# A change to a kernel

A Trainium2 kernel in raw Bass. Each change is traced through the code before it is run; then its result is given, and at the end why.

## The inputs

From the reference program:

~~~python
D_MODEL = 1024
BATCH = 1
SEQ = 128
DEPTH = 2
DEC_BATCH = 1
DEC_SEQ = 512
PAST_LEN = 256
GRID_W = 64
GLA_HEADS = 4
GLA_DV = D_MODEL // 8
GLA_DK = GLA_DV // 2
GLA_RANK = 16
GLA_TAU = 16.0
GLA_CHUNK = 32
GMLP_CHUNK = 128
GMLP_CH = 128
GMLP_GROUPS = (D_MODEL // 2) // GMLP_CH
ATTN_HEADS = 8
ATTN_KV_HEADS = 2
ATTN_HEAD_DIM = 64
ATTN_GROUP = ATTN_HEADS // ATTN_KV_HEADS
WINDOW = 128
ATTN_BLOCK = 128
ROPE_BASE = 10000.0
BRANCH_W = D_MODEL // 2
N_BRANCH = 3
N_GROUPS = 4
EXPERTS_PER_GROUP = 4
N_EXPERTS = N_GROUPS * EXPERTS_PER_GROUP
TOP_K_IN_GROUP = 2
EXPERT_FF = D_MODEL // 4
LN_EPS = 1e-5
IN_WIDTHS = (GLA_HEADS * GLA_DK, GLA_HEADS * GLA_DK, GLA_HEADS * GLA_DV, GLA_HEADS * GLA_DV,
             GLA_RANK, GLA_RANK, 2 * GMLP_GROUPS * GMLP_CH,
             ATTN_HEADS * ATTN_HEAD_DIM, ATTN_KV_HEADS * ATTN_HEAD_DIM, ATTN_KV_HEADS * ATTN_HEAD_DIM,
             N_BRANCH * D_MODEL)
IN_COLS = sum(IN_WIDTHS)
F32 = jnp.float32
~~~

The reference program's inputs, by name, type and shape:

~~~text
x_prompt: float32 [1, 128, 1024]
x_sample: float32 [1, 512, 1024]
state_gla: float32 [1, 2, 2, 4, 64, 128]
cache_k: float32 [1, 2, 256, 2, 64]
cache_v: float32 [1, 2, 256, 2, 64]
c: float32 [1, 1024]
c_ctx: float32 [1024]
ada_w: float32 [2, 1024, 6144]
ada_b: float32 [2, 6144]
w_in: float32 [2, 1024, 6432]
gla_gate_w: float32 [2, 2, 16, 256]
gla_gate_b: float32 [2, 2, 256]
gla_norm_g: float32 [2, 512]
gmlp_ln_g: float32 [2, 512]
gmlp_ln_b: float32 [2, 512]
gmlp_ws: float32 [2, 4, 128, 128]
gmlp_bs: float32 [2, 4, 128]
attn_sink: float32 [2, 8]
w_branch: float32 [2, 3, 512, 1024]
w_out: float32 [2, 1024, 1024]
ln1_g: float32 [2, 1024]
ln1_b: float32 [2, 1024]
ln2_g: float32 [2, 1024]
ln2_b: float32 [2, 1024]
router_group_w: float32 [2, 1024, 4]
router_group_b: float32 [2, 4]
router_expert_w: float32 [2, 1024, 16]
router_expert_b: float32 [2, 16]
expert_w_gate: float32 [2, 16, 1024, 256]
expert_w_up: float32 [2, 16, 1024, 256]
expert_w_down: float32 [2, 16, 256, 1024]
~~~

## The kernel

This version passes the check below. Parts that the changes do not touch are left out, as marked.

~~~python
from contextlib import ExitStack
import numpy as np
import concourse.bass as bass
from concourse import mybir
F32, I32, BF16 = mybir.dt.float32, mybir.dt.int32, mybir.dt.bfloat16
ALU, ACT, AXL = mybir.AluOpType, mybir.ActivationFunctionType, mybir.AxisListType
P = 128
D = 1024
KD = D // P
DEPTH = 2
T = 5
TOK = T * P
HALF = TOK // 2
CTX = 256
GRID_W = 64
GLA_H, DK, DV, RANK = 4, 64, 128, 16
PAIRS = GLA_H // 2
GLA_TAU = 16.0
HEADS, KV_HEADS, HD = 8, 2, 64
# ... lines 20 to 26 left out
TILES = 26
BIG = 1e30
C_AQ, C_AK, C_AV, C_AG, C_LR, C_U, C_V, C_CQ, C_CK, C_MG = 0, 256, 512, 1024, 1536, 1568, 2080, 2592, 3104, 3360
V_COND, V_NEXT, V_ADA, V_NORM, V_GB, V_ROWS = 0, 16, 32, 80, 84, 88
UNITS = T * HEADS
MOD_FIRST, MOD_ALL = 8, 24
RING = 6
BLK = 2048
# ... lines 35 to 42 stand in the diff
    jobs, blocks = [], []
    def job(eng, *key):
        jobs.append((key, eng))
    def block(name, last):
        blocks.append((name, last))
# ... lines 48 to 58 left out
    for c in range(4):
        job("D", "z", c)
        name, col = ("vtok", C_V) if c < 2 else ("av", C_AV)
# ... lines 62 to 85 left out
    for c in range(5):
        if c < 4:
            job("A", "ktok", c)
        if c:
            job("D", "kv", c - 1)
    for p in range(PAIRS):
        for t in range(T + 1):
            if t < T:
                job("D", "gs", p, t)
                if rot_beside(p, t) is not None:
# ... lines 96 to 110 stand in the diff
                if q % 2 == 0:
                    block(("mg", half, n, q // 2), ("gate", half, n, q + 1))
                    block(("wb", half, n, q // 2), ("proj", half, n, q + 1))
                job("A", "gate", half, n, q)
                job("D", "proj", half, n, q)
                b = mod_beside(12 * half + 4 * n + q)
# ... lines 117 to 145 left out
    moved = {}
# ... lines 147 to 150 left out
        moved[key] = (eng, count[eng])
    assert len(blocks) % RING == 0
    return jobs, number, moved, blocks, moe_block
JOBS, NUMBER, MOVED, BLOCKS, MOE_BLOCK = build_tables()
# ... lines 155 to 161 stand in the diff
    _at += _width
CONST_W = _at
def const_tile():
    c = np.zeros((P, CONST_W), np.float32)
    r, q = np.arange(P)[:, None], np.arange(P)[None, :]
    def put(name, values):
        at, width = CONST[name]
        c[:, at:at + width] = values
    put("ident", r == q)
# ... lines 171 to 177 stand in the diff
        for i in range(quarter):
            swap[base + quarter + i, base + i] = -1.0
            swap[base + i, base + quarter + i] = 1.0
    put("swap", swap)
    freq = np.power(np.float32(10000.0), -np.arange(quarter, dtype=np.float32) / np.float32(quarter)).astype(np.float32)
    tok = np.arange(4 * P)
    row, col = (tok // GRID_W).astype(np.float32), (tok % GRID_W).astype(np.float32)
# ... lines 185 to 199 left out
def build_program(nc, A):
    with ExitStack() as ctx:
        def sb(name, width, dt=F32, parts=P):
            return ctx.enter_context(nc.sbuf_tensor(name, [parts, width], dt))
        per_layer = []
        def sem(name):
            per_layer.append(ctx.enter_context(nc.semaphore(name)))
            return per_layer[-1]
        const = sb("const", CONST_W)
        hT = sb("hT", KD * TOK)
        ring = sb("ring", RING * BLK)
        br = sb("br", 12 * TOK)
        mg = sb("mg", KD * TOK)
        xr = sb("xr", T * D)
        ar = sb("ar", 11904)
        vst = sb("vst", P)
# ... lines 216 to 222 stand in the diff
        sink = sb("sink", 2 * HEADS)
        rw = sb("rw", KD * LOGITS)
        rb = sb("rb", LOGITS)
# ... lines 226 to 232 stand in the diff
        ident = cst("ident")
        eps = cst("eps")
        h3 = hT[:, :].rearrange("p (k t) -> p k t", k=KD)
        br3 = br[:, :].rearrange("p (k t) -> p k t", k=12)
        mg3 = mg[:, :].rearrange("p (k t) -> p k t", k=KD)
        x3 = xr[:, :].rearrange("p (t d) -> p t d", t=T)
        av = xr[:, 0:2560].rearrange("p (t c) -> p t c", t=T)
# ... lines 240 to 242 left out
        late_rows = [xr[0:2, D * i:D * (i + 1)] for i in range(3)] + [small[0:2, :]]
        lng = br[:, 5120:5632]
# ... lines 245 to 253 stand in the diff
        ktok = [ar[:, 4480 + 640 * i:5120 + 640 * i] for i in range(2)]
        kvt = ar[:, 5760:7040].rearrange("p (t c) -> p t c", t=T)
        kT = ar[:, 7040:8320].rearrange("p (g t) -> p g t", g=KV_HEADS)
        kcT = ar[:, 8320:8832].rearrange("p (g t) -> p g t", g=KV_HEADS)
        ckn = ar[:, 8832:9088].rearrange("p (a c) -> p a c", a=2)
        cvn = ar[:, 9088:9344].rearrange("p (a c) -> p a c", a=2)
        lr = ar[:, 9344:9984]
# ... lines 261 to 270 left out
        R = {}
        at = 8448
        for name, width in (("lg", T * LOGITS), ("ge", 20), ("G", 20), ("gx", 20), ("gm", 5), ("gs", 5), ("gp", 5),
                            ("es", 20), ("e2", 20), ("E1", 20), ("E2", 20), ("m1", 5), ("m2", 5), ("dq", 5),
                            ("w1", 5), ("w2", 5), ("big", 80), ("M1", 80), ("M2", 80), ("M", 80), ("rk", 96),
                            ("cmp", 80), ("nt", 16), ("end", 16), ("base", 16), ("pos", 10), ("ex", TILES + 1),
                            ("exc", TILES * NE), ("pairs", TILES // 2)):
# ... lines 278 to 293 left out
        PS = ctx.enter_context(nc.psum_tensor("PS", [P, 4, 1024], F32))
        x_in = A["x"]
# ... lines 296 to 303 stand in the diff
        act_step, dve_step = sem("act_step"), sem("dve_step")
        acc_ready = sem("acc_ready")
        abs_done, softplus, decay_ready, exp_ready, qk_ready = (
            sem(n) for n in ("abs_done", "softplus", "decay_ready", "exp_ready", "qk_ready"))
# ... lines 308 to 314 stand in the diff
        gexp_in, gexp = sem("gexp_in"), sem("gexp")
        silu_ready = sem("silu_ready")
        xg_in = [sem(f"xg_in{i}") for i in range(2)]
        y_stored = [sem(f"y_stored{i}") for i in range(2)]
        yg_in = [[sem(f"yg_in{t}{w}") for w in range(2)] for t in range(T)]
        experts_done = sem("experts_done")
        x2_last = sem("x2_last")
        x2_scaled, places_ready = sem("x2_scaled"), sem("places_ready")
        mod_stored, mod_rows_in = sem("mod_stored"), sem("mod_rows_in")
        first_scaled, rs_ready, x_norm = sem("first_scaled"), sem("rs_ready"), sem("x_norm")
        yg_used, x2_done, out_stored, kv_out = sem("yg_used"), sem("x2_done"), sem("out_stored"), sem("kv_out")
        start_moved, start_filled, start_acc, start_step, cond_ready = (
            ctx.enter_context(nc.semaphore(n)) for n in ("start_moved", "start_filled", "start_acc", "start_step", "cond_ready"))
        start_landed = [ctx.enter_context(nc.semaphore(f"start_landed{i}")) for i in range(RING)]
# ... lines 329 to 331 left out
        def wait_filled(eng, key, more=0):
            eng.wait_ge(filled, NUMBER[key] + 1 + more)
            return slot(key)
        def wait_moved(eng, key, more=0):
            who, n = MOVED[key]
            eng.wait_ge(MOVED_SEM[who], n + more)
        def wait_slot(pe, key):
            n = NUMBER[key]
            if n >= 4:
                wait_moved(pe, JOBS[n - 4][0])
            return slot(key)
# ... lines 343 to 349 left out
        def tok2(ap):
            return ap.rearrange("p (h t) -> p h t", h=2)
# ... lines 352 to 358 stand in the diff
            def __call__(self, instruction):
                self.n += 1
                instruction.then_inc(self.semaphore, 1)
                self.eng.wait_ge(self.semaphore, self.n)
# ... lines 363 to 383 left out
        with nc.Block() as block:
            @block.scalar
            def _(act):
                at, width = 0, P + 3
                act.dma_start(const[:, at:width], A["const"][:, at:width]).then_inc(start_in, 16)
# ... lines 389 to 400 left out
                    sp.dma_start(ring[:, b % RING * BLK:(b % RING + 1) * BLK].rearrange("p (k c) -> p k c", k=KD),
                                 A["ada_w"][0, :, 256 * b:256 * (b + 1)].rearrange("(k p) c -> p k c", p=P)).then_inc(start_landed[b % RING], 16)
# ... lines 403 to 409 stand in the diff
            @block.tensor
            def _(pe):
                pe.wait_ge(start_in, 16 * 4)
                nc.tensor.transpose(PS[:, 0, 0:V_ADA], vst[0:V_ADA, :], ident[0:V_ADA, 0:V_ADA])\
# ... lines 414 to 432 left out
            def _(dve):
# ... lines 434 to 448 left out
                nc.vector.tensor_scalar(mod[:, 16:32], mod[:, 16:32], 1.0, None, ALU.add).then_inc(start_moved, 1)
        with nc.Fori(0, DEPTH) as l:
            with nc.Block() as block:
                next_layer = (l + 1) % DEPTH
                def block_source(l, name):
                    kind = name[0]
# ... lines 455 to 458 left out
                    if kind == "wb":
                        col = 512 * name[1] + 256 * name[3]
                        return A["w_branch"][l, name[2], :, col:col + 256].rearrange("(k p) c -> p k c", p=P)
                    if kind == "mg":
                        col = C_MG + name[2] * D + 512 * name[1] + 256 * name[3]
# ... lines 464 to 531 left out
                    yield rb[:, 0:NG], A["router_group_b"][l, :].partition_broadcast(P)
                    yield rb[:, NG:LOGITS], A["router_expert_b"][l, :].partition_broadcast(P)
# ... lines 534 to 542 stand in the diff
                        pool.dma_start(dst, src).then_inc(router_in, 16)
# ... lines 544 to 552 stand in the diff
                    for c in range(4):
                        wait_moved(pool, ("kv", c))
                        pool.dma_start(A["new_state"][l, c // 2, 2 * (c % 2):2 * (c % 2) + 2, :, :].rearrange("h k v -> (h k) v"),
                                       t1[:, c, 0, :]).then_inc(kv_out, 16)
                    pool.wait_ge(kv_out, 16 * 6)
# ... lines 558 to 561 left out
                    wait_filled(pool, ("pv", UNITS // 2 - 1))
# ... lines 563 to 565 left out
                    pool.wait_ge(x_copied, 16)
# ... lines 567 to 574 left out
                    pool.wait_ge(zeroed, 16)
# ... lines 576 to 590 left out
                    for t in range(T - 1):
# ... lines 592 to 595 left out
                        nc.gpsimd.tensor_tensor(x, x, bcA[:, 3, :], ALU.add).then_inc(x2_done, 1)
# ... lines 597 to 601 left out
                def _(pe):
                    def mm(out, lhsT, rhs, start, stop):
                        return nc.tensor.matmul(out, lhsT, rhs, start=start, stop=stop, skip_group_check=True)
                    def turn(out, in_):
                        n = in_.shape[0]
                        return nc.tensor.transpose(out, in_, ident[0:n, 0:n])
                    def feature_major(key, w, rhs3, cols, k0=0):
                        ps = wait_slot(pe, key)
                        k_n = w.shape[1]
                        m = cols.stop - cols.start
                        for h in range(2):
                            for k in range(k_n):
                                last = mm(ps[0:m, 512 * h:512 * h + HALF], w[:, k, cols], rhs3[:, k0 + k, HALF * h:HALF * (h + 1)],
                                          k == 0, k == k_n - 1)
                        last.then_inc(filled, 1)
                    def token_major(key, w, lhs3, t):
# ... lines 618 to 621 left out
                        last.then_inc(filled, 1)
                    def view(ap, k):
                        return ap.rearrange("p (k c) -> p k c", k=k)
                    pe.wait_ge(x_in_sem, 16)
                    pe.wait_ge(const_in, 16)
                    for k in range(KD):
                        ps = wait_slot(pe, ("hT", k))
                        for t in range(T):
                            last = turn(ps[:, P * t:P * (t + 1)], x3[:, t, P * k:P * (k + 1)])
                        last.then_inc(filled, 1)
                    pe.wait_ge(vectors_in, 16 * 4)
                    ps = wait_slot(pe, ("vec",))
                    turn(ps[:, 0:V_ROWS], vst[0:V_ROWS, :]).then_inc(filled, 1)
# ... lines 635 to 652 stand in the diff
                        for t in range(T):
                            token_major((name, c % 2, t), w, h3, t)
                    for name, col in (("ag", C_AG), ("u", C_U), ("cq", C_CQ)):
                        for c in range(4):
                            if c % 2 == 0:
                                w = view(wait_block(pe, ("win", col + P * c, 256)), KD)
# ... lines 659 to 666 left out
                    last.then_inc(filled, 1)
                    ps = wait_slot(pe, ("kcT",))
# ... lines 669 to 673 left out
                    last.then_inc(filled, 1)
                    for g in range(KV_HEADS):
                        wait_moved(pe, ("ckv", T - 1))
                        ps = wait_slot(pe, ("kT", g))
# ... lines 678 to 681 left out
                        last.then_inc(filled, 1)
                    def swapped(c):
                        wait_moved(pe, ("cq", c) if c < 4 else ("kT", c - 4))
                        ps = wait_slot(pe, ("rot", c))
                        src = br3[:, 8 + c, P:TOK] if c < 4 else kT[:, c - 4, P:TOK]
                        mm(ps[:, 0:4 * P], cst("swap"), src, True, True).then_inc(filled, 1)
                    pe.wait_ge(vn_ready, 1)
                    wait_moved(pe, ("wsT",))
                    for g in range(4):
# ... lines 691 to 693 left out
                        last.then_inc(filled, 1)
                    pe.wait_ge(qk_ready, 4)
                    for c in range(5):
                        if c < 4:
# ... lines 698 to 700 left out
                            last.then_inc(filled, 1)
                        if c:
                            wait_moved(pe, ("ktok", c - 1))
                            ps = wait_slot(pe, ("kv", c - 1))
                            for t in range(T):
                                for j in range(2):
                                    head = 2 * ((c - 1) % 2) + j
                                    last = mm(ps[64 * j:64 * j + 64, P * t:P * (t + 1)],
                                              ktok[(c - 1) % 2][:, P * t + 64 * j:P * t + 64 * j + 64],
                                              av[:, t, DV * head:DV * (head + 1)], True, True)
                            last.then_inc(filled, 1)
                    for p in range(PAIRS):
# ... lines 713 to 720 stand in the diff
                                                  mg3[rows, 2 * d + p, P * t:P * (t + 1)], True, True)
                                last.then_inc(filled, 1)
# ... lines 723 to 726 left out
                            if t:
                                u = t - 1
                                wait_moved(pe, ("gs", p, u))
# ... lines 730 to 742 stand in the diff
                        pe.wait_ge(square_ready, h + 1)
                        ps = wait_slot(pe, ("ms", h))
                        for half in range(2):
                            last = mm(ps[:, 512 * half:512 * half + HALF], cst("ones"), sq[h % 2][:, HALF * half:HALF * (half + 1)],
                                      True, True)
# ... lines 748 to 796 stand in the diff
                        pe.wait_ge(acc_ready, m + 1)
                        if b < MOD_FIRST:
                            last = column_sums(ps, acc[b % 2])
                        else:
                            for c in range(2):
                                mm(ps[0:2, 0:256], cst("pick")[:, c:c + 2], acc[b % 2][:, 256 * c:256 * (c + 1)], c == 0, False)
# ... lines 803 to 805 left out
                        last.then_inc(filled, 1)
                    pe.wait_ge(bra_ready, GLA_H)
                    pe.wait_ge(brb_ready, 4)
                    wait_moved(pe, ("pv", UNITS // 2 - 1))
                    for half in range(2):
                        for n in range(3):
                            for q in range(4):
                                if q % 2 == 0:
                                    w = view(wait_block(pe, ("mg", half, n, q // 2)), KD)
                                    wb = view(wait_block(pe, ("wb", half, n, q // 2))[:, 0:4 * 256], 4)
# ... lines 816 to 820 left out
                    def router_product(t):
# ... lines 822 to 826 left out
                        last.then_inc(filled, 1)
                    pe.wait_ge(router_in, 16 * 4)
                    w = [view(wait_block(pe, ("wout", cb)), KD) for cb in range(4)]
                    for t in range(T + 2):
                        for cb in range(4 if t < T else 0):
# ... lines 832 to 834 left out
                            last.then_inc(filled, 1)
# ... lines 836 to 874 left out
                    def rows_turned(j, n):
# ... lines 876 to 879 left out
                        last.then_inc(filled, 1)
                    def hidden_turned(j, n):
# ... lines 882 to 885 left out
                        last.then_inc(filled, 1)
# ... lines 887 to 908 left out
                def _(act):
                    step = Steps(act, act_step)
                    def f(out, in_, func, **kw):
                        return nc.scalar.activation(out, in_, func, **kw)
                    def moved(instruction):
                        instruction.then_inc(act_moved, 1)
                    for dst, src in vector_loads(l):
                        act.dma_start(dst, src).then_inc(vectors_in, 16)
                    def root(t, before):
                        act.wait_ge(var_ready, before + t + 1)
                        f(st[:, 40 + t:41 + t], st[:, 13 + 2 * t:14 + 2 * t], ACT.Sqrt, bias=eps).then_inc(std_ready, 1)
                    for k in range(1, KD, 2):
                        ps = wait_filled(act, ("hT", k))
# ... lines 922 to 928 stand in the diff
                    wait_moved(act, ("vec",))
                    for c in range(4):
# ... lines 931 to 933 left out
                        f(tok2(bufA), ps2(ps), ACT.Abs, bias=vec[:, V_GB + c:V_GB + c + 1]).then_inc(abs_done, 1)
                        act.wait_ge(abs_done, c + 1)
                        step(f(bufA, bufA, ACT.Exp, scale=-1.0))
                        f(bufA, bufA, ACT.Ln, bias=1.0).then_inc(softplus, 1)
# ... lines 938 to 944 left out
                        f(er[:, 15 * c:15 * c + 15], er[:, 15 * c:15 * c + 15], ACT.Exp, scale=1.0 / GLA_TAU).then_inc(exp_ready, 1)
# ... lines 946 to 949 left out
                    f(st[:, 40:45], st[:, 12:22].rearrange("p (t v) -> p t v", v=2)[:, :, 1], ACT.Sqrt, bias=eps).then_inc(std_ready, 1)
# ... lines 951 to 955 left out
                    ps = wait_filled(act, ("kcT",))
# ... lines 957 to 970 left out
                    def head_roots(heads):
                        for h in heads:
                            ps = wait_filled(act, ("ms", h))
                            step(f(tok2(sq[h % 2]), ps2(ps), ACT.Ln, scale=1.0 / DV, bias=eps))
                        for h in heads:
                            moved(f(sq[h % 2], sq[h % 2], ACT.Exp, scale=-0.5))
# ... lines 977 to 1004 stand in the diff
                            for q in range(4):
                                ps = wait_filled(act, ("gate", half, n, q))
                                if m >= 2:
                                    before = divmod(m - 2, 12)
                                    wait_moved(act, ("proj", before[0], before[1] // 4, before[1] % 4))
# ... lines 1010 to 1025 left out
                    f(R["ge"], R["ge"], ACT.Exp).then_inc(gexp, 1)
                    act.wait_ge(gexp_in, 2)
                    f(R["dq"], R["dq"], ACT.Exp).then_inc(gexp, 1)
# ... lines 1029 to 1034 left out
                    def rows_stored(s, more, stores, tile):
# ... lines 1036 to 1039 left out
                        act.dma_start(rows[bass.ds(P * tile, P), :], ys[s % 2]).then_inc(y_stored[s % 2], 16)
# ... lines 1041 to 1075 left out
                def _(dve):
                    step = Steps(dve, dve_step)
                    V = nc.vector
                    def moved(instruction):
                        instruction.then_inc(dve_moved, 1)
                    def bc(ap, shape):
                        return ap.to_broadcast(shape)
                    def tt(out, a, b, op):
                        return V.tensor_tensor(out, a, b, op)
                    def stats(x, t, width):
                        parts = width // 512
# ... lines 1087 to 1100 left out
                    def modulation(b):
# ... lines 1102 to 1105 left out
                        vector, at = b // 4 - 2, 256 * (b % 4)
# ... lines 1107 to 1175 left out
                    for g in range(4):
                        ps = wait_filled(dve, ("mix", g))
                        bias = bc(bsb[:, P * g:P * (g + 1)].unsqueeze(1), [P, T, P])
# ... lines 1179 to 1181 left out
                        tt(br3[:, 4 + g, :], br3[:, 4 + g, :], tmp5, ALU.mult).then_inc(brb_ready, 1)
# ... lines 1183 to 1212 left out
                    def head_gated(h):
                        wait_moved(dve, ("ms", h))
                        wait_moved(dve, ("ag", h))
# ... lines 1216 to 1242 stand in the diff
                    m = 0
                    for half in range(2):
                        for n in range(3):
                            for q in range(4):
# ... lines 1247 to 1249 left out
                                ps = wait_filled(dve, ("proj", half, n, q))
                                wait_moved(dve, ("gate", half, n, q))
                                if n == 0:
                                    moved(tt(out, ps2(ps), tok2(sig[m % 2]), ALU.mult))
                                else:
                                    moved(tt(tok2(gtmp), ps2(ps), tok2(sig[m % 2]), ALU.mult))
                                    wait_moved(dve, ("proj", half, n, q))
                                    last = tt(out, out, tok2(gtmp), ALU.add)
                                    if n == 2:
                                        last.then_inc(merged, 1)
                                        dve.wait_ge(merged, 4 * half + q + 1)
# ... lines 1261 to 1376 left out
                            step(V.scalar_tensor_tensor(out=out, in0=yg[t][1], scalar=R["w2"][:, t:t + 1], in1=out,
                                                        op0=ALU.mult, op1=ALU.add))
# ... lines 1379 to 1393 left out
def launch_arrays(nc, arrays):
    A = {}
    for name, a in arrays.items():
        A[name] = nc.dram_tensor(f"in_{name}_dram", a.shape, mybir.dt.from_np(a.dtype), kind="ExternalInput").ap()
    for name, shape in _OUTS:
        A[name] = nc.dram_tensor(f"out_{name}_dram", shape, F32, kind="ExternalOutput").ap()
    A["mod_rows"] = nc.dram_tensor("mod_rows", (4, 2, D), F32, kind="Internal").ap()
    A["rows"] = nc.dram_tensor("rows", ((TILES + 1) * P, D), F32, kind="Internal").ap()
# ... lines 1402 to 1407 left out
    arrays["const"] = const_tile()
# ... lines 1409 to 1413 left out
~~~

## The check

Each version is built for the chip and then run in the instruction-level simulator with its race detector on. The run must end, and the outputs must be finite and agree with the reference within bounds. A version can fail by a data race, a semaphore race, a deadlock, NaN or inf, wrong values, a read of memory that it has not written, or a refusal by the build. The simulator fills memory that was never written with NaN and refuses most reads of bytes that still belong to an earlier tile.

## Change 1, to the kernel above

~~~diff
--- before.py
+++ after.py
@@ -35,8 +35,12 @@
 def rot_beside(p, t):
     c = 3 * p + t - 1
     return c if 1 <= t <= 3 else None
-def heads_beside(i):
-    return {3: (0, 1), 9: (2, 3)}.get(i, ())
+def heads_beside(u):
+    return {2: (0, 1), 5: (2, 3)}.get(u, ())
+def key_tiles(n):
+    local = [("new", m) for m in ([0] if n == 0 else range(max(1, n - 1), min(4, n + 1) + 1))]
+    cached = [] if n == 0 else [("old", 0), ("old", 1)]
+    return local + cached if n == 1 else cached + local
 def mod_beside(m):
     return (MOD_FIRST + m) % MOD_ALL
 def build_tables():
@@ -96,15 +100,17 @@
                     job("D", "rot", rot_beside(p, t))
             if t:
                 job("A", "o", p, t - 1)
-    for i in range(UNITS + 3):
-        for h in heads_beside(i):
+    for u in range(UNITS // 2 + 2):
+        for h in heads_beside(u):
             job("A", "ms", h)
-        if i < UNITS:
-            job("A", "s", i)
-        if 2 <= i < UNITS + 2:
-            job("A", "pT", i - 2)
-        if i >= 4 and i % 2 == 0:
-            job("D", "pv", (i - 4) // 2)
+        for i in (2 * u, 2 * u + 1):
+            if i < UNITS:
+                job("D", "s", i)
+        for i in (2 * u - 2, 2 * u - 1):
+            if 0 <= i < UNITS:
+                job("A", "pT", i)
+        if u >= 2:
+            job("D", "pv", u - 2)
     for half in range(2):
         for n in range(3):
             for q in range(4):
@@ -155,7 +161,7 @@
 BLOCK_NO = {name: n for n, (name, _) in enumerate(BLOCKS)}
 PER_TILE = 4
 CONST, _at = {}, 0
-for _name, _width in (("ident", P), ("pick", 3), ("ones", P), ("before", P), ("gla_mask", 2 * P), ("att_mask", 2 * P), ("swap", P),
+for _name, _width in (("ident", P), ("pick", 3), ("ones", P), ("before", P), ("gla_mask", 2 * P), ("att_mask", 7 * P), ("swap", P),
                       ("cos", 4 * P), ("sin", 4 * P), ("run", TOK), ("eps", 1), ("over", 5), ("first", 4),
                       ("tile", TILES)):
     CONST[_name] = (_at, _width)
@@ -171,7 +177,8 @@
     put("ones", 1.0)
     put("before", r < q)
     put("gla_mask", np.concatenate([r <= q, r >= q], 1))
-    put("att_mask", np.where(np.concatenate([q >= r, q <= r], 1), 0.0, -BIG))
+    off = np.zeros((P, 2 * P), bool)
+    put("att_mask", np.where(np.concatenate([off, q < r, off[:, 0:P], q > r, off], 1), -BIG, 0.0))
     quarter = HD // 4
     swap = np.zeros((P, P), np.float32)
     for base in range(0, P, 2 * quarter):
@@ -216,7 +223,7 @@
         vec = sb("vec", V_ROWS)
         mod = sb("mod", 32)
         cs = sb("cs", 16)
-        w2 = sb("w2", 512, parts=32)
+        w2 = sb("w2", 512)
         small = sb("small", 8 * P)
         wsT = small[:, 0:4 * P]
         bsb = small[:, 4 * P:8 * P]
@@ -226,7 +233,6 @@
         st = sb("st", 64)
         er = sb("er", 4 * 15)
         sm = sb("sm", 16)
-        zero = sb("zero", D // 2)
         def cst(name, parts=P):
             at, width = CONST[name]
             return const[0:parts, at:at + width]
@@ -245,9 +251,8 @@
         lnb = br[:, 5632:6144]
         aqk = ar[:, 0:2560].rearrange("p (c t) -> p c t", c=4)
         t1 = ar[:, 0:2560].rearrange("p (c t v) -> p c t v", c=4, t=T)
-        pbuf = [ar[:, 640 * i:640 * (i + 1)] for i in range(3)]
-        pTbuf = [ar[:, 1920 + 640 * i:2560 + 640 * i] for i in range(4)]
-        diag = [ar[:, 4480 + P * i:4480 + P * (i + 1)] for i in range(3)]
+        pbuf = [ar[:, 641 * i:641 * (i + 1)] for i in range(4)]
+        pTbuf = [ar[:, 2564 + 640 * i:3204 + 640 * i] for i in range(4)]
         bufA, bufM, bufB = (ar[:, 2560 + 640 * i:3200 + 640 * i] for i in range(3))
         gsb = [ar[:, 2560 + 512 * i:3072 + 512 * i] for i in range(2)]
         tmp5 = ar[:, 3584:4224]
@@ -296,8 +301,8 @@
         y_out = A["y"]
         mod_rows = A["mod_rows"]
         rows = A["rows"]
-        start_in, const_in, x_in_sem, x_copied, w2_zero, zeroed, zero_set = (
-            ctx.enter_context(nc.semaphore(n)) for n in ("start_in", "const_in", "x_in", "x_copied", "w2_zero", "zeroed", "zero_set"))
+        start_in, const_in, x_in_sem, x_copied, w2_zero, zeroed = (
+            ctx.enter_context(nc.semaphore(n)) for n in ("start_in", "const_in", "x_in", "x_copied", "w2_zero", "zeroed"))
         filled, act_moved, dve_moved = sem("filled"), sem("act_moved"), sem("dve_moved")
         landed = [sem(f"landed{i}") for i in range(RING)]
         vectors_in, gates_in, mixer_in, router_in = (sem(n) for n in ("vectors_in", "gates_in", "mixer_in", "router_in"))
@@ -308,7 +313,7 @@
         var_ready, std_ready, vn_ready = sem("var_ready"), sem("std_ready"), sem("vn_ready")
         rope_ready, states_in, square_ready, bra_ready = (
             sem(n) for n in ("rope_ready", "states_in", "square_ready", "bra_ready"))
-        negmax, esink, p_ready = sem("negmax"), sem("esink"), sem("p_ready")
+        exp_done, p_ready = sem("exp_done"), sem("p_ready")
         merged, brb_ready, x_back, ln_rows = sem("merged"), sem("brb_ready"), sem("x_back"), sem("ln_rows")
         x1_done, h2_ready, masks_ready, route_ready, scattered = (
             sem(n) for n in ("x1_done", "h2_ready", "masks_ready", "route_ready", "scattered"))
@@ -352,7 +357,10 @@
         def ps2(ps):
             return ps.rearrange("p (h t) -> p h t", h=2)[:, :, 0:HALF]
         def keys_of(n):
-            return P if n == 0 else CTX + (2 if n in (1, 4) else 3) * P
+            return P * len(key_tiles(n))
+        def mask_of(n):
+            at = CONST["att_mask"][0] + (3 * P if n == 1 else 0)
+            return const[:, at:at + keys_of(n)]
         class Steps:
             def __init__(self, eng, semaphore):
                 self.eng, self.semaphore, self.n = eng, semaphore, 0
@@ -403,7 +411,6 @@
             @block.gpsimd
             def _(pool):
                 pool.memset(w2[:, :], 0.0).then_inc(w2_zero, 1)
-                pool.memset(zero[:, :], 0.0).then_inc(zero_set, 1)
                 pool.wait_ge(start_landed[3], 16)
                 pool.dma_start(x3, x_in.rearrange("(t p) d -> p t d", p=P)).then_inc(x_in_sem, 16)
                 pool.dma_start(const[:, P + 3:CONST_W], A["const"][:, P + 3:CONST_W]).then_inc(const_in, 16)
@@ -534,9 +541,10 @@
                 @block.gpsimd
                 def _(pool):
                     pool.wait_ge(w2_zero, 1)
-                    for d in range(2):
-                        pool.dma_start(w2[RANK * d:RANK * (d + 1), 256 * d:256 * (d + 1)], A["gla_gate_w"][l, d, :, :])\
-                            .then_inc(gates_in, 16)
+                    for h in range(2):
+                        for d in range(2):
+                            pool.dma_start(w2[64 * h + RANK * d:64 * h + RANK * (d + 1), 256 * d:256 * (d + 1)], A["gla_gate_w"][l, d, :, :])\
+                                .then_inc(gates_in, 16)
                     for dst, src in mixer_loads(l):
                         pool.dma_start(dst, src).then_inc(mixer_in, 16)
                     for dst, src in router_loads(l):
@@ -544,9 +552,9 @@
                     with pool.If(l < 1):
                         pool.dma_start(y_out, x_in).then_inc(x_copied, 16)
                         wait_filled(pool, ("kT", 0))
-                        pool.wait_ge(zero_set, 1)
-                        pool.dma_start(rows.rearrange("(p n) (k c) -> p (n k) c", p=P, k=2),
-                                       zero[:, :].unsqueeze(1).to_broadcast([P, (TILES + 1) * 2, D // 2])).then_inc(zeroed, 16)
+                        pool.wait_ge(const_in, 16)
+                        pool.dma_start(rows.rearrange("(p n) (k c) -> p (n k) c", p=P, k=4),
+                                       cst("att_mask")[:, 0:2 * P].unsqueeze(1).to_broadcast([P, (TILES + 1) * 4, 2 * P])).then_inc(zeroed, 16)
                     wait_moved(pool, ("ckv", 0))
                     pool.dma_start(A["new_k"][l, :, :], kvt[:, 0, 0:P]).then_inc(kv_out, 16)
                     pool.dma_start(A["new_v"][l, :, :], kvt[:, 0, P:2 * P]).then_inc(kv_out, 16)
@@ -635,18 +643,22 @@
                     for k in range(KD):
                         wait_moved(pe, ("hT", k))
                     w = view(wait_block(pe, ("win", C_LR, 32))[:, 0:32 * KD], KD)
-                    feature_major(("lr",), w, h3, slice(0, 32))
+                    ps = wait_slot(pe, ("lr",))
+                    for k in range(KD):
+                        for h in range(2):
+                            last = mm(ps[64 * h:64 * h + 32, 0:HALF], w[:, k, :], h3[:, k, HALF * h:HALF * (h + 1)], k == 0, k == KD - 1)
+                    last.then_inc(filled, 1)
                     for name, col in (("aq", C_AQ), ("ak", C_AK)):
                         w = view(wait_block(pe, ("win", col, 256)), KD)
                         for c in range(2):
                             feature_major((name, c), w, h3, slice(P * c, P * (c + 1)))
                     wait_moved(pe, ("lr",))
-                    pe.wait_ge(gates_in, 16 * 2)
+                    pe.wait_ge(gates_in, 16 * 4)
                     for c in range(4):
                         ps = wait_slot(pe, ("z", c))
                         for h in range(2):
-                            last = mm(ps[:, 512 * h:512 * h + HALF], w2[0:32, P * c:P * (c + 1)], lr[0:32, HALF * h:HALF * (h + 1)],
-                                      True, True)
+                            rank = slice(64 * h, 64 * h + 32)
+                            last = mm(ps[:, 512 * h:512 * h + HALF], w2[rank, P * c:P * (c + 1)], lr[rank, 0:HALF], True, True)
                         last.then_inc(filled, 1)
                         name, col = ("vtok", C_V) if c < 2 else ("av", C_AV)
                         w = view(wait_block(pe, ("win", col + 256 * (c % 2), 256)), KD)
@@ -713,8 +725,8 @@
                         for t in range(T + 1):
                             if t < T:
                                 ps = wait_slot(pe, ("gs", p, t))
-                                for j in range(2):
-                                    for d in range(2):
+                                for d in range(2):
+                                    for j in range(2):
                                         rows = slice(64 * j, 64 * j + 64)
                                         last = mm(ps[:, 512 * j + P * d:512 * j + P * (d + 1)],
                                                   mg3[rows, 4 + 2 * d + p, P * t:P * (t + 1)],
@@ -730,13 +742,13 @@
                                 ps = wait_slot(pe, ("o", p, u))
                                 for j in range(2):
                                     head = 2 * p + j
-                                    out = ps[:, 512 * j:512 * j + P]
                                     for d in range(2):
-                                        last = mm(out, av[:, u, DV * head:DV * (head + 1)],
+                                        last = mm(ps[:, 512 * j:512 * j + P], av[:, u, DV * head:DV * (head + 1)],
                                                   gsb[u % 2][:, P * (2 * j + d):P * (2 * j + d + 1)], d == 0, d == 1 and u == 0)
-                                    for d in range(2 if u else 0):
+                                for d in range(2 if u else 0):
+                                    for j in range(2):
                                         rows = slice(64 * j, 64 * j + 64)
-                                        last = mm(out, t1[rows, 2 * d + p, u, :], mg3[rows, 2 * d + p, P * u:P * (u + 1)],
+                                        last = mm(ps[:, 512 * j:512 * j + P], t1[rows, 2 * d + p, u, :], mg3[rows, 2 * d + p, P * u:P * (u + 1)],
                                                   False, d == 1)
                                 last.then_inc(filled, 1)
                     def head_squares(h):
@@ -748,49 +760,46 @@
                         last.then_inc(filled, 1)
                     pe.wait_ge(rope_ready, 6)
                     wait_moved(pe, ("kcT",))
-                    def local_tiles(n):
-                        return [0] if n == 0 else list(range(max(1, n - 1), min(4, n + 1) + 1))
-                    for i in range(UNITS + 3):
-                        for head in heads_beside(i):
+                    for u in range(UNITS // 2 + 2):
+                        for head in heads_beside(u):
                             head_squares(head)
-                        if i < UNITS:
-                            n, h = divmod(i, HEADS)
-                            g, rows = h // 4, slice(64 * (h % 2), 64 * (h % 2) + 64)
-                            ps = wait_slot(pe, ("s", i))
-                            q = br3[rows, 8 + h // 2, P * n:P * (n + 1)]
-                            if n == 0:
-                                last = mm(ps[:, 0:P], q, kT[rows, g, 0:P], True, True)
-                            else:
-                                mm(ps[:, 0:CTX], q, kcT[rows, g, :], True, True)
-                                col = CTX
-                                for m in local_tiles(n):
-                                    last = mm(ps[:, col:col + P], q, kT[rows, g, P * m:P * (m + 1)], True, m == n)
-                                    if m != n:
-                                        which = 0 if m < n else 1
-                                        last = mm(ps[:, col:col + P], ident, cst("att_mask")[:, P * which:P * (which + 1)], False, True)
-                                    col += P
-                            last.then_inc(filled, 1)
-                        if 2 <= i < UNITS + 2:
-                            u = i - 2
-                            n = u // HEADS
-                            tiles = (0 if n == 0 else 2) + len(local_tiles(n))
-                            pe.wait_ge(p_ready, u + 1)
-                            ps = wait_slot(pe, ("pT", u))
-                            for m in range(tiles):
-                                last = mm(ps[:, P * m:P * (m + 1)], pbuf[u % 3][:, P * m:P * (m + 1)], diag[u % 3], True, True)
-                            last.then_inc(filled, 1)
-                        if i >= 4 and i % 2 == 0:
-                            m = (i - 4) // 2
+                        if u < UNITS // 2:
+                            n, pair = divmod(u, HEADS // 2)
+                            g = pair // 2
+                            both = [wait_slot(pe, ("s", 2 * u + j)) for j in range(2)]
+                            runs = []
+                            for a, (kind, m) in enumerate(key_tiles(n)):
+                                if a % 2 == 0:
+                                    runs.append([P * a, kind, m, 0])
+                                elif kind != runs[-1][1]:
+                                    raise AssertionError(n)
+                                runs[-1][3] += P
+                            for col, kind, m, width in runs:
+                                for j in range(2):
+                                    half = slice(64 * j, 64 * j + 64)
+                                    keys = kT[half, g, P * m:P * m + width] if kind == "new" else kcT[half, g, P * m:P * m + width]
+                                    last = mm(both[j][:, col:col + width], br3[half, 8 + pair, P * n:P * (n + 1)], keys, True, True)
+                                    if col == runs[-1][0]:
+                                        last.then_inc(filled, 1)
+                        for i in (2 * u - 2, 2 * u - 1):
+                            if 0 <= i < UNITS:
+                                pe.wait_ge(p_ready, i + 1)
+                                ps = wait_slot(pe, ("pT", i))
+                                for m in range(len(key_tiles(i // HEADS))):
+                                    last = turn(ps[:, P * m:P * (m + 1)], pbuf[i % 4][:, P * m:P * (m + 1)])
+                                last.then_inc(filled, 1)
+                        if u >= 2:
+                            m = u - 2
                             n, pair = divmod(m, HEADS // 2)
+                            g = pair // 2
                             wait_moved(pe, ("pT", 2 * m + 1))
                             ps = wait_slot(pe, ("pv", m))
-                            for j in range(2):
-                                g = (2 * pair + j) // 4
-                                values = [] if n == 0 else [cvn[:, a, HD * g:HD * (g + 1)] for a in range(2)]
-                                values += [kvt[:, a, P + HD * g:P + HD * (g + 1)] for a in local_tiles(n)]
-                                for a, v in enumerate(values):
+                            tiles = key_tiles(n)
+                            for a, (kind, t) in enumerate(tiles):
+                                v = kvt[:, t, P + HD * g:P + HD * (g + 1)] if kind == "new" else cvn[:, t, HD * g:HD * (g + 1)]
+                                for j in range(2):
                                     last = mm(ps[64 * j:64 * j + 64, 0:P], v, pTbuf[(2 * m + j) % 4][:, P * a:P * (a + 1)],
-                                              a == 0, a == len(values) - 1)
+                                              a == 0, a == len(tiles) - 1)
                             last.then_inc(filled, 1)
                     def modulation(m, b):
                         ps = wait_slot(pe, ("mod", b))
@@ -922,7 +931,8 @@
                         f(h3[:, k, 0:P], ps[:, 0:P], ACT.Identity, scale=mod3[:, 8 + k, 1:2], bias=mod3[:, k, 1:2])
                         moved(f(h3[:, k, P:TOK], ps[:, P:TOK], ACT.Identity, scale=mod3[:, 8 + k, 0:1], bias=mod3[:, k, 0:1]))
                     ps = wait_filled(act, ("lr",))
-                    moved(f(tok2(lr[0:32, :]), ps2(ps)[0:32], ACT.Copy))
+                    f(lr[0:32, 0:HALF], ps[0:32, 0:HALF], ACT.Copy)
+                    moved(f(lr[64:96, 0:HALF], ps[64:96, 0:HALF], ACT.Copy))
                     for c in range(2):
                         ps = wait_filled(act, ("aq", c))
                         moved(f(tok2(aqk[:, c, :]), ps2(ps), ACT.Copy, scale=DK ** -0.5))
@@ -977,28 +987,24 @@
                     wait_moved(act, ("o", PAIRS - 1, T - 1))
                     head_square(0)
                     head_square(1)
-                    act.wait_ge(kv_out, 16 * 6)
-                    for i in range(UNITS + 2):
-                        head_roots(heads_beside(i))
-                        for head in heads_beside(i + 1):
+                    for u in range(UNITS // 2 + 1):
+                        head_roots(heads_beside(u))
+                        for head in heads_beside(u + 1):
                             if head >= 2:
                                 head_square(head)
-                        if i < UNITS:
-                            n, h = divmod(i, HEADS)
-                            ps = wait_filled(act, ("s", i))
-                            act.wait_ge(negmax, i + 1)
-                            if i >= 3:
-                                wait_filled(act, ("pT", i - 3))
-                            nm, rsum, es = (sm[:, 3 * a + i % 3:3 * a + i % 3 + 1] for a in range(3))
-                            moved(f(pbuf[i % 3][:, 0:keys_of(n)], ps[:, 0:keys_of(n)], ACT.Exp, scale=HD ** -0.5, bias=nm, accum_out=rsum))
-                            f(es, sink[:, h:h + 1], ACT.Exp, bias=nm).then_inc(esink, 1)
-                        if i >= 2:
-                            u = i - 2
-                            n = u // HEADS
-                            ps = wait_filled(act, ("pT", u))
-                            if u >= 4:
-                                wait_filled(act, ("pv", (u - 4) // 2))
-                            moved(f(pTbuf[u % 4][:, 0:keys_of(n)], ps[:, 0:keys_of(n)], ACT.Copy))
+                        for i in (2 * u, 2 * u + 1):
+                            if i < UNITS:
+                                keys = keys_of(i // HEADS) + 1
+                                wait_moved(act, ("s", i))
+                                f(pbuf[i % 4][:, 0:keys], pbuf[i % 4][:, 0:keys], ACT.Exp, scale=-1.0, bias=sm[:, i % 4:i % 4 + 1],
+                                  accum_out=sm[:, 4 + i % 4:5 + i % 4]).then_inc(exp_done, 1)
+                        for i in (2 * u - 2, 2 * u - 1):
+                            if 0 <= i < UNITS:
+                                keys = keys_of(i // HEADS)
+                                ps = wait_filled(act, ("pT", i))
+                                if i >= 4:
+                                    wait_filled(act, ("pv", (i - 4) // 2))
+                                moved(f(pTbuf[i % 4][:, 0:keys], ps[:, 0:keys], ACT.Copy))
                     m = 0
                     for half in range(2):
                         for n in range(3):
@@ -1216,27 +1222,29 @@
                         step(V.scalar_tensor_tensor(out=oT[:, h, :], in0=oT[:, h, :], scalar=vec[:, V_NORM + h:V_NORM + h + 1],
                                                        in1=sq[h % 2], op0=ALU.mult, op1=ALU.mult))
                         tt(br3[:, h, :], br3[:, h, :], oT[:, h, :], ALU.mult).then_inc(bra_ready, 1)
-                    for i in range(UNITS + 3):
-                        if i < UNITS:
+                    dve.wait_ge(kv_out, 16 * 6)
+                    for u in range(UNITS // 2 + 2):
+                        both = [i for i in (2 * u, 2 * u + 1) if i < UNITS]
+                        for i in both:
                             n, h = divmod(i, HEADS)
+                            keys = keys_of(n)
                             ps = wait_filled(dve, ("s", i))
-                            if i >= 3:
-                                dve.wait_ge(esink, i - 2)
-                            step(V.tensor_reduce(sm[:, 9 + i % 2:10 + i % 2], ps[:, 0:keys_of(n)], AXL.X, ALU.max))
-                            V.tensor_scalar(sm[:, i % 3:i % 3 + 1], sm[:, 9 + i % 2:10 + i % 2], -(HD ** -0.5), sink[:, HEADS + h:HEADS + h + 1],
-                                            ALU.mult, ALU.min).then_inc(negmax, 1)
-                        if 1 <= i <= UNITS:
-                            u = i - 1
-                            dve.wait_ge(esink, u + 1)
-                            step(tt(sm[:, 11:12], sm[:, 3 + u % 3:4 + u % 3], sm[:, 6 + u % 3:7 + u % 3], ALU.add))
-                            step(V.reciprocal(sm[:, 12:13], sm[:, 11:12]))
-                            if u >= 3:
-                                wait_filled(dve, ("pT", u - 3))
-                            V.tensor_scalar(diag[u % 3], ident, sm[:, 12:13], None, ALU.mult).then_inc(p_ready, 1)
-                        for head in heads_beside(i - 1):
+                            if i >= 4:
+                                wait_filled(dve, ("pT", i - 4))
+                            own = sink[:, HEADS + h:HEADS + h + 1]
+                            V.tensor_copy(pbuf[i % 4][:, keys:keys + 1], own)
+                            moved(V.tensor_tensor_reduce(out=pbuf[i % 4][:, 0:keys], in0=ps[:, 0:keys], in1=mask_of(n), scale=-(HD ** -0.5),
+                                                         scalar=own, op0=ALU.add, op1=ALU.min, accum_out=sm[:, i % 4:i % 4 + 1]))
+                        for i in both:
+                            keys = keys_of(i // HEADS)
+                            dve.wait_ge(exp_done, i + 1)
+                            step(V.reciprocal(sm[:, 8 + i % 4:9 + i % 4], sm[:, 4 + i % 4:5 + i % 4]))
+                            V.tensor_scalar(pbuf[i % 4][:, 0:keys], pbuf[i % 4][:, 0:keys], sm[:, 8 + i % 4:9 + i % 4], None, ALU.mult)\
+                                .then_inc(p_ready, 1)
+                        for head in heads_beside(u):
                             head_gated(head)
-                        if i >= 4 and i % 2 == 0:
-                            m = (i - 4) // 2
+                        if u >= 2:
+                            m = u - 2
                             n, pair = divmod(m, HEADS // 2)
                             ps = wait_filled(dve, ("pv", m))
                             moved(V.tensor_copy(br3[:, 8 + pair, P * n:P * (n + 1)], ps[:, 0:P]))
~~~

### Trace

1. The hunks, nearly in order.
- `heads_beside` now returns heads at u = 2 and 5. `key_tiles` is new.
- The job table goes by pairs: two `s` jobs (now "D"), two `pT` ("A"), one `pv` ("D").
- `att_mask` goes from 2P to 7P columns, with its values added by DVE.
- `w2` gets 128 partitions, and `zero` is removed.
- `pbuf` becomes 4 × 641 and `pTbuf` moves to 2564. `diag` is gone.
- `negmax`/`esink` are replaced by `exp_done`, and `mask_of` is new.
- `rows` is cleared from the mask columns.
- `w2` gets four loads. `lr` is split over partitions 0:32 and 64:96, and `z` follows.
- `gs`, `o`, `s`, `pT` and `pv` products are reordered.
- ACT's exponent works in place, and DVE does scores, normalising and the `kv_out` wait.

2. Masks. For n=0 the only tile is new 0, and mask columns 0:P are zero. For n=1 the order is new1, new2, old0, old1, and `mask_of` starts at 3P: off, `q > r`, off, off. That is four tiles ending at 7P.
For n=2 the order is old0, old1, new1, new2, new3 from column 0: off, off, `q < r`, off, `q > r`. For n=4 it is old, old, new3, new4: off, off, `q < r`, off. The old allowed sets were q >= r below and q <= r above, so these are their complements. Width 2+1+1+1+2 = 7P matches `CONST`.

3. Score products. For n=2 the runs are (0, old 0, 256), (256, new 1, 256), (512, new 3, 128). No run crosses column 512, which is the bank edge of a two-bank slot. For n=4 they are (0, old, 256) and (256, new 3, 256). The kind never changes inside a run, so the assertion stays silent.
Could the row halves collide in PSUM? j=0 writes slot `both[0]` and j=1 writes `both[1]`, so the banks differ. Each j increments `filled` on its own last product, j=0 first, matching table order 2u, 2u+1. PE matmuls complete in program order, so counts keep their meaning.

4. Slots and deadlock, middle trip. The order is s(2u), s(2u+1), pT(2u-2), pT(2u-1), pv(u-2).
- s(2u) needs job n-4 = s(2u-1).
- s(2u+1) needs pT(2u-4).
- pT(2u-2) needs pT(2u-3).
- pT(2u-1) needs pv(u-3).
- pv(u-2) needs s(2u), which DVE moves at the top of its trip u.
DVE's s(2u) waits for filled pT(2u-4), issued in PE trip u-1. ACT's copy of pT(2u-2) waits for pv(u-3), also PE trip u-1. No cycle arises.

5. Trips with heads. At u=2, ms0 needs s2, ms1 needs s3, s4 needs pT0 and s5 needs pT1; all come from trip 1. At u=5, ms2 needs s9, ms3 needs pT6, s10 needs pT7, s11 needs pv2, and pT8 needs ms2, which `head_roots` moves first in ACT trip 5.
`head_square(2)` runs in ACT trip 4, and DVE gates heads 0 and 1 in trip 2, so the reuse of `sq[0]` has its consumer well before. ACT's moved order (ms, then pT) and DVE's (s, s, pv) match the table.
Ends: u=20 does pT 38, 39 and pv 18; u=21 does pv 19. ACT stops at u=20, which holds its last job. All counts end together.

6. Softmax arithmetic. The tensor_tensor_reduce writes (s+mask)·(-1/8) and takes the minimum with `own`. The old `ALU.min` use shows that `own` is the negated sink. ACT then forms exp(-out + min) = exp(s/8 - max). Column `keys` holds `own`, so it contributes the sink term to `accum_out`. A masked entry is about 1.25e29 before negation, so its exponential is 0 and finite. The exponent covers keys+1 columns, at most 641, all written first.
Is the instruction legal? One input is PSUM and one SBUF, all start at partition 0, and the output is fp32. The Trainium skill does not say whether its starting scalar may be a `[P,1]` operand of this builder; nothing printed contradicts it.

7. Hazards on `pbuf` and `sm`. The tensor_copy carries no increment, but the next DVE instruction does, and the Trainium skill's PSUM page states that the VectorE queue is strict FIFO. Does that give completion of the copy too? The unmodified code hands over a two-part `h3` copy the same way on ACT; the copy and reduce touch disjoint columns.
At reuse, `wait_filled(dve, ("pT", i - 4))` follows PE's `p_ready` wait, so the old normalising and its read of `sm[8+i%4]` are finished. ACT's read of `sm[i%4]` is closed by `exp_done`. The reciprocal goes through `step` before its use. The normalising reads after `exp_done >= i+1`, and PE transposes after `p_ready >= i+1`.

8. `ar` overlays. `pbuf` covers 0:2564 and `pTbuf` 2564:5124. `t1` (0:2560) is read by the state DMAs; `dve.wait_ge(kv_out, 16 * 6)` now guards it on the first writer. PE's reads of `t1` and `gsb` precede filled s0. ACT's removed wait is inherited through `dve_moved`. `ktok` (4480:5760) was last read before `kv` filled. Lines 261 to 270 are left out, so where `sq` lies is not visible.
Could DVE waiting on `kv_out` hang? The printed pool waits before it are kT filled, `const_in`, ckv and kv, all earlier than attention.

9. Gate path. `lr` puts two interleaved groups at partitions 0:32 and 64:96 of one bank. Does the second start clear the first? The Trainium skill's PSUM page limits the clear to the bank × written quadrants, so 0 and 2 are separate. ACT copies both halves. `z` pairs `w2[rank]` and `lr[rank]` on equal partitions, and row tiles 0 and 2 write banks 512·h apart. The memset covers all of `w2`, four loads give 64, and PE waits `16 * 4`.

10. `gs` and `o`. The 64-row products alternate between banks 512·j, and each bank sees only one row half among neighbours. In `o`, starts come from the K=128 products; additions follow with `False`, with stop on d == 1. For `pv`, j=0 and j=1 share a bank, but occupy quadrants 0–1 and 2–3, with full-height rows. Interleaved starts there touch separate bits.

11. `rows` clear. Mask columns 0:2P are 0.0. The destination is 27·4 = 108 pieces of 256 per partition, equal to the broadcast. `const_in` is waited for. Descriptors of 1 KiB number 128·108 = 13824, against a 256 KiB ring side of 16-byte entries, 16384. It fits.

12. Space. `const` is 3367 words = 13468 B. Adding hT 20480, ring 49152, br 30720, mg 20480, xr 20480, ar 47616 and vst 512 gives 202908. Adding vec 352, mod 128, cs 64, w2 2048, small 4096, sink 64, rw 640, rb 80, st 256, er 240 and sm 64 gives 210940. The limit is about 208 KiB, leaving about 1,900 B. Growth is 2560 - 2048 = 512 B. `w2` costs nothing more, since its bytes were reserved on all partitions. Any allocation in left-out lines cannot be added.

13. Weighing. No fault is established. The riskiest new access is DVE's write of `pbuf` over `t1` and over recycled probabilities; `dve.wait_ge(kv_out, 16 * 6)` and `wait_filled(dve, ("pT", i - 4))` close it. Residual risk lies in the reduce instruction's scalar operand and the slack of about 1,900 B. The forecast is a pass.

Verdict before the run: it passes the check (chance of passing: 83 in 100).

### Result

The version passed the check. It also gave the right result on a Trainium2 chip.

## Why change 1 passed

A near version failed with a data race:

~~~text
RaceCondition: Single-core race (core 0)
WRITE(ar) without proper synchronization with prior op READ(ar) that updates kv_out to 48, but this WRITE only waited on kv_out >= 0. The prior op is SDMA packets on SWDGE queue 0 (qPoolDynamic) engines 0,1,2,3,4,5,6,7,8,9,10,11,12,13,14,15 (#23 on engine 0).
Prior Instruction I-963 :  PL DMACopy wait:S[dve_moved]>=27 out=[dt.float32@out_new_state_dram_set:R[Pool_tmp_904][[128, 128], [1, 128]], R64[Pool_bcreg1_lo:Pool_bcreg1_hi]] in=[dt.float32@ar_set:[[11904, 128], [1, 128]], R64[Pool_bcreg1_lo:Pool_bcreg1_hi]] queue=qPoolDynamic mode=Copy oob_is_err=True cce_op=AluOpType.bypass single_packet=False ant_dge_precooked=False  update:S[kv_out]+=16
[cut]
~~~

From that version to this one:

~~~diff
--- before.py
+++ after.py
@@ -988,5 +988,4 @@
                     head_square(0)
                     head_square(1)
-                    act.wait_ge(kv_out, 16 * 6)
                     for u in range(UNITS // 2 + 1):
                         head_roots(heads_beside(u))
@@ -1224,4 +1223,5 @@
                                                        in1=sq[h % 2], op0=ALU.mult, op1=ALU.mult))
                         tt(br3[:, h, :], br3[:, h, :], oT[:, h, :], ALU.mult).then_inc(bra_ready, 1)
+                    dve.wait_ge(kv_out, 16 * 6)
                     for u in range(UNITS // 2 + 2):
                         both = [i for i in (2 * u, 2 * u + 1) if i < UNITS]
~~~

The easiest place to break was the reuse of `ar`. `t1` is `ar[:, 0:2560]`, and the Pool queue's DMAs to `A["new_state"]` read `t1[:, c, 0, :]`. `pbuf[i]` is `ar[:, 641 * i:641 * (i + 1)]`.

Before the change, ACT's exponent wrote `pbuf` first, and `act.wait_ge(kv_out, 16 * 6)` stood in front of it. Now DVE writes `pbuf` first. The near version kept the wait on ACT. Nothing that DVE waited for before unit 0 implied that the state DMAs had finished: `("s", 0)` filled speaks only for PE and for what PE had waited for, and `kv_out` was not among that.

The message shows this. The DMA that brings `kv_out` to 48 is the third of six, the store for c = 0, which reads columns 0:128. The write "only waited on kv_out >= 0". The writing instruction is cut. It is likely DVE's first `tensor_tensor_reduce` into `pbuf[0][:, 0:128]`, since the unit 0 `tensor_copy` touches only column 128.

`dve.wait_ge(kv_out, 16 * 6)` covers all six DMAs (96) before the first write. ACT reaches its exponent through `wait_moved(act, ("s", i))`, so it inherits that order. The deciding rule is in the code and the message: the writer itself must be ordered after the full DMA count. The Trainium skill's DMA page agrees that only the full increment shows a transfer has finished.

The trace in hindsight. Step 8 decided it: it named `t1` under `pbuf`, the new first writer, and ACT's inherited order. The near run confirms that this wait is needed.

One list in step 8 is false: "The printed pool waits before it are kT filled, `const_in`, ckv and kv". `pool.wait_ge(w2_zero, 1)` also stands before. It is met from the start block, so the conclusion holds. Step 1 also says that the `s` and `pT` products are only reordered: `s` also merges tiles into wider products and drops the mask products, and `pT` replaces the product with `diag` by a transpose with `ident`.

The recounted slot chain, the 3367 `const` columns, the 210940 bytes and the 13824 descriptors agree. Step 12's router sizes and its total rest partly on left-out lines.

The result settles step 6's doubt about a `[P,1]` starting scalar and step 12's doubt about space. The left-out place of `sq` caused no reported race. Step 7 closed the `tensor_copy` handover partly by likeness to ACT code; no failure came from it.

To carry over. When a change moves the first write of a reused SBUF region to another engine, check that this engine, and not only the former writer, is ordered after the full count of every DMA that still reads the old contents, by its own wait or by one that it inherits from another engine.
